# A change to a kernel

A Trainium2 kernel in Tile for eight cores. Each change is traced through the code before it is run; then its result is given, and at the end why.

## The inputs

From the reference program:

~~~python
D_MODEL = 1024
BATCH = 1
SEQ = 1024
DEPTH = 2
GRID_W = 64
CTX_LEN = 256
N_MIXERS = 2
D_RNN = 1024
RG_HEADS = 8
RG_BLOCK = D_RNN // RG_HEADS
RG_CONV = 4
RG_C = 8.0
POOL_WINDOWS = (2, 4, 8, 16)
N_POOL_GROUPS = len(POOL_WINDOWS)
POOL_GROUP = D_MODEL // N_POOL_GROUPS
D_FF = 3 * D_MODEL
FFN_CONV = 3
N_MOD = 6
N_RG_LAYERS = (DEPTH + 1) // 2
N_POOL_LAYERS = DEPTH // 2
EPS = 1e-6
kernel_name = "hybrid_rglru_pool_dit_trunk"
_drawn_inputs = setup_float32
def setup_float32(seed: int = 0) -> dict:
    key = jax.random.key(0)
    ks = iter(jax.random.split(key, 32))
    f32 = jnp.float32
    def nrm(shape, scale):
        return jax.random.normal(next(ks), shape, f32) * scale
    a0 = jax.random.uniform(next(ks), (N_RG_LAYERS, 2, D_RNN), f32, 0.9, 0.999)
    return {
        "x": nrm((BATCH, SEQ, D_MODEL), 1.0),
        "c": nrm((BATCH, D_MODEL), 1.0),
        "ctx": nrm((BATCH, CTX_LEN, D_MODEL), 1.0),
        "c_ctx": nrm((D_MODEL,), 1.0),
        "ada_w": nrm((DEPTH, D_MODEL, N_MOD * D_MODEL), 0.5 * D_MODEL ** -0.5),
        "ada_b": nrm((DEPTH, N_MOD * D_MODEL), 0.01),
        "norm_pre_mix": 1.0 + nrm((DEPTH, D_MODEL), 0.05),
        "norm_post_mix": 1.0 + nrm((DEPTH, D_MODEL), 0.05),
        "norm_pre_ffn": 1.0 + nrm((DEPTH, D_MODEL), 0.05),
        "norm_post_ffn": 1.0 + nrm((DEPTH, D_MODEL), 0.05),
        "rg_w_in": nrm((N_RG_LAYERS, D_MODEL, 2 * D_RNN), D_MODEL ** -0.5),
        "rg_conv_w": nrm((N_RG_LAYERS, RG_CONV, D_RNN), RG_CONV ** -0.5),
        "rg_conv_b": nrm((N_RG_LAYERS, D_RNN), 0.01),
        "rg_gate_a_w": nrm((N_RG_LAYERS, 2, RG_HEADS, RG_BLOCK, RG_BLOCK), RG_BLOCK ** -0.5),
        "rg_gate_a_b": nrm((N_RG_LAYERS, 2, D_RNN), 0.01),
        "rg_gate_x_w": nrm((N_RG_LAYERS, 2, RG_HEADS, RG_BLOCK, RG_BLOCK), RG_BLOCK ** -0.5),
        "rg_gate_x_b": nrm((N_RG_LAYERS, 2, D_RNN), 0.01),
        "rg_lambda": jnp.log(a0) - jnp.log1p(-a0),
        "rg_w_out": nrm((N_RG_LAYERS, D_RNN, D_MODEL), D_RNN ** -0.5),
        "pool_w": nrm((N_POOL_LAYERS, N_POOL_GROUPS, POOL_GROUP, POOL_GROUP), POOL_GROUP ** -0.5),
        "pool_b": nrm((N_POOL_LAYERS, D_MODEL), 0.01),
        "pool_scale": 1.0 + nrm((N_POOL_LAYERS, D_MODEL), 0.1),
        "ffn_w_up": nrm((DEPTH, D_MODEL, 2 * D_FF), D_MODEL ** -0.5),
        "ffn_conv_w": nrm((DEPTH, FFN_CONV, D_FF), FFN_CONV ** -0.5),
        "ffn_conv_b": nrm((DEPTH, D_FF), 0.01),
        "ffn_w_down": nrm((DEPTH, D_FF, D_MODEL), D_FF ** -0.5),
    }
def setup_float32(seed=0):
    import zlib
    import numpy as np
    out = dict(_drawn_inputs(seed))
    spreads = {}
    factors = {'ctx': 4.244,
     'norm_post_mix': 2.679,
     'norm_post_ffn': 2.917,
     'rg_conv_b': 6.093,
     'rg_gate_a_b': 39.289,
     'rg_gate_x_b': 23.543,
     'pool_b': 8.0,
     'ffn_conv_b': 8.0}
    for name, (base, spread) in spreads.items():
        noise = np.random.default_rng([zlib.crc32(name.encode()), seed]).standard_normal(out[name].shape)
        drawn = base * np.exp(spread * noise) if base else spread * noise
        out[name] = __import__('jax').numpy.asarray(drawn.astype(out[name].dtype))
    for name, factor in factors.items():
        out[name] = (out[name] * factor).astype(out[name].dtype)
    return out
def setup_inputs():
    return {k: jnp.asarray(v).astype(jnp.bfloat16) for k, v in setup_float32(0).items()}
~~~

## The kernel

This version passes the check below. Parts that the changes do not touch are left out, as marked.

~~~python
import numpy as np
import concourse.bass as bass
import concourse.tile as tile
from concourse import mybir
from concourse.libnrt import PhysicalAddress, get_dma_mask_from_physical, logical_to_physical_core_id
F32 = mybir.dt.float32
BF = mybir.dt.bfloat16
A = mybir.ActivationFunctionType
OP = mybir.AluOpType
ET = mybir.EngineType
GROUPS = [list(range(8))]
EPS = 1e-6
# ... lines 13 to 18 stand in the diff
        "ctx": (None, S8, None),
        "rg_conv_w": (None, None, S8),
        "rg_conv_b": (None, S8),
        "rg_gate_a_w": (None, None, S8, None, None),
        "rg_gate_x_w": (None, None, S8, None, None),
        "rg_gate_a_b": (None, None, S8),
        "rg_gate_x_b": (None, None, S8),
        "rg_lambda": (None, None, S8),
# ... lines 27 to 29 left out
def pool_tables():
    q = np.zeros((4, 16, 64, 16, 64), np.float32)
    ic = np.zeros((4, 1024), np.float32)
    for g, w in enumerate((2, 4, 8, 16)):
        def band(n):
            t = np.arange(n)
            lo, hi = np.clip(t - w // 2, 0, n), np.clip(t + w // 2, 0, n)
            s = np.arange(n)[:, None]
            return ((s >= lo[None]) & (s < hi[None])).astype(np.float32), (hi - lo).astype(np.float32)
        br, cr = band(16)
        bc, cc = band(64)
# ... lines 41 to 46 left out
def kernel(tc, ins, outs):
# ... lines 48 to 50 left out
    ins = {k: t[tuple(slice(None) for _ in t.shape)] for k, t in ins.items()}
# ... lines 52 to 57 left out
    pid = nc.sync.partition_id()
# ... lines 59 to 61 left out
def body(tc, nc, ins, out, tabs, pid, P):
    v, act, pe, gp, sp = nc.vector, nc.scalar, nc.tensor, nc.gpsimd, nc.sync
    def after(d, on):
        tc.add_manual_dep(
            d.ins, on.ins.name,
            mybir.DependencyInfo(mybir.DependencyClass.Sync, mybir.DependencyReason.DATA),
            reason="order")
        return d
    def pt(shape, dt, name, **kw):
        return P.tile(shape, dt, name=name, **kw)
    class Exchange:
        def __init__(self, outs_):
            self.outs = outs_
            self.cm = tc.collective(replica_groups=GROUPS, shared_outs=outs_, sems=len(outs_))
        def __enter__(self):
            self.cc = self.cm.__enter__()
            return self
        def __exit__(self, *a):
            return self.cm.__exit__(*a)
        def send(self, i, mine, **kw):
            n = self.cc.remote_dma_broadcast_einops(self.outs[i], mine, remote_sem=self.cc.sems[i], **kw)
            self.cc.wait_inc(self.cc.sems[i], n, acquire=[self.outs[i]])
    GATHER = dict(repeat="R p f -> S p R f")
    A2A = dict(rearrange="R p (S f) -> S p R f")
    ident = pt([128, 128], BF, "ident")
    ones_f = pt([128, 128], F32, "ones_f")
    ones_s = pt([128, 128], BF, "ones_s")
    mhalf = pt([128, 1], F32, "mhalf")
# ... lines 90 to 96 stand in the diff
    ada0v = ins["ada_w"][0].rearrange("(k p) n -> p k n", p=128)
    ada1v = ins["ada_w"][1].rearrange("(k p) n -> p k n", p=128)
    wiv = ins["rg_w_in"][0].rearrange("(k p) n -> p k n", p=128)
    arenaA = pt([128, 8192], BF, "arenaA", tag="wd0")
    adaA = arenaA[:, 0:2048].rearrange("p (k n) -> p k n", k=8)
    adaB = arenaA[:, 2048:6144].rearrange("p (k n) -> p k n", k=8)
    ada1 = pt([128, 8192], BF, "arenaB", tag="wd1")[:, 0:6144].rearrange("p (k n) -> p k n", k=8)
# ... lines 104 to 107 left out
        return t.rearrange("p (k n) -> p k n", k=shape[1]) if len(shape) == 3 else t
    winr = carve(0, [128, 8, 128])
    wing = carve(1024, [128, 8, 128])
    wlr = carve(2048, [128, 8, 128])
    wlg = carve(3072, [128, 8, 128])
    wc = carve(4096, [128, 8, 128])
    gw = pt([128, 4, 128], BF, "gw")
# ... lines 115 to 132 stand in the diff
    v.memset(mhalf[:], -0.5)
    v.memset(epsc[:], EPS)
    v.memset(ones_f[:], 1.0)
    v.memset(ones_s[:], 1.0)
# ... lines 137 to 143 stand in the diff
    sq = pt([128, 512], BF, "sq")
    sqb = pt([128, 512], BF, "sqb")
    xhat = pt([128, 1024], BF, "xhat")
    xT = [pt([128, 8, b - a], BF, f"xT{c}") for c, (a, b) in enumerate(CUT)]
    xall = [pt([128, 8, 8, b - a], BF, f"xall{c}") for c, (a, b) in enumerate(CUT)]
    resT = pt([128, 8, 128], BF, "resT")
    x1T = pt([128, 8, 128], BF, "x1T")
    x1 = pt([128, 1024], BF, "x1")
    x2 = None
    wup = [pt([128, 8, 1024], BF, "wup0", tag="wup0")[:, :, 0:768], pt([128, 8, 768], BF, "wup1")]
    w_out = pt([128, 8, 1024], BF, "w_out", tag="big16")
# ... lines 155 to 157 left out
    def small(name, n=1, p=128):
        return pt([p, n], F32, name)
    def by_core(t, c):
        return t.rearrange("p (r t) -> p r t", r=8)[:, :, CUT[c][0]:CUT[c][1]]
    def cols(ps, c):
        return ps[:, 0:8 * (CUT[c][1] - CUT[c][0])]
    def cols_r(ps, c):
        return cols(ps, c).rearrange("p (r i) -> p r i", r=8)
# ... lines 166 to 172 stand in the diff
        m = small(name + "_m", p=n)
        v.tensor_scalar(m[:], parts[0], parts[1], EPS, OP.add, OP.add)
        r = small(name + "_r", p=n)
        gp.tensor_tensor(r[:], m[:], mhalf[0:n, :], OP.pow)
        return r
    def prefetch(func):
        act.activation(junk[:], epsc[:], func)
    def warm(n, ps, on=None):
        for i in range(n):
            m = pe.matmul(ps[:, 0:512], lhsT=ones_s[:], rhs=wz[:], start=True, stop=True)
            if i == 0 and on is not None:
                after(m, on)
    def make_row(name, gate, gain, eng):
        gc = small(name + "_c", 8)
        eng.tensor_tensor(gc[:], gate, gain, OP.mult)
        d = pt([128, 8, 128], F32, name + "_d", tag="rowdiag")
        eng.tensor_tensor(d[:], ident[:].unsqueeze(1).to_broadcast([128, 8, 128]),
                        gc[:].unsqueeze(2).to_broadcast([128, 8, 128]), OP.mult)
        row = pt([128, 1024], F32, name)
        ps = {}
        def spread(h, ps_of):
            ps[h] = ps_of(f"{name}_p{h}")
            pe.matmul(ps[h][:], lhsT=ones_f[:], rhs=d[:, 4 * h:4 * h + 4, :], start=True, stop=True)
        def finish(h):
            act.copy(row[:, 512 * h:512 * h + 512], ps[h][:])
# ... lines 198 to 234 left out
    with tc.sbuf_pool(name="rg", bufs=1) as B, tc.psum_pool(name="smps", bufs=2) as SM:
        def bt(shape, dt, name, **kw):
            return B.tile(shape, dt, name=name, **kw)
        def sm(shape, dt, name):
            return SM.tile(shape, dt, name=name, tag="sm")
# ... lines 240 to 242 left out
        ex = Exchange([gA[:]] + [flat(xall[c]) for c in range(3)] + [flat(call)])
# ... lines 244 to 247 left out
        s0 = [small(f"x0s{h}") for h in range(2)]
        act.activation(sq[:], x_in[:, 0:512], A.Square, scale=1.0 / 32.0, accum_out=s0[0][:])
        sqd = bt([128, 512], BF, "sqd")
        v.scalar_tensor_tensor(sqd[:], x_in[:, 512:1024], 1.0 / 1024.0, x_in[:, 512:1024], OP.mult, OP.mult,
                               accum_out=s0[1][:])
# ... lines 253 to 261 left out
        v.tensor_scalar(xhat[:, 0:512], x_in[:, 0:512], rx[:], None, OP.mult)
        act.activation(xhat[:, 512:1024], x_in[:, 512:1024], A.Copy, scale=rx[:])
        xp = sm([128, 8, 128], BF, "xp")
        for fb in range(8):
            pe.transpose(xp[:, fb, :], xhat[:, 128 * fb:128 * fb + 128], ident[:])
        v.tensor_copy(xT[2][:], xp[:, :, slice(*CUT[2])])
        mps = sm([128, 2, 2], F32, "mpsA")
# ... lines 269 to 272 left out
        mA = bt([128, 4], F32, "mA")
        v.tensor_copy(mA[:], mps[:].rearrange("p i s -> p (i s)"))
        act.copy(xT[1][:], xp[:, :, slice(*CUT[1])])
        v.tensor_copy(xT[0][:], xp[:, :, slice(*CUT[0])])
        ex.send(0, mA[:], **GATHER)
        for c in (2, 1, 0):
            ex.send(1 + c, xT[c][:].rearrange("p k i -> p (k i)"), **GATHER)
        sc0 = [small(f"c0s{h}", p=32) for h in range(2)]
        for h in range(2):
# ... lines 282 to 295 stand in the diff
                        adab(0, 0, 16).unsqueeze(2).to_broadcast([128, 16, 2]), OP.add)
        acol = bt([128, 2, 8], F32, "acol")
        shb = bt([128, 2, 8], BF, "shb")
        v.scalar_tensor_tensor(acol[:, 0], mod0[:, 8:16, 0], 1.0, parA[:, 0:8], OP.add, OP.mult)
        for k in range(8):
            v.tensor_scalar(wlr[:, k, :], winr[:, k, :], acol[:, 0, k:k + 1], None, OP.mult)
        for s in range(2):
            v.tensor_copy(shb[:, s], mod0[:, 0:8, s])
        chat = bt([32, 1024], BF, "chat")
        v.tensor_scalar(chat[:], ctx_in[:], rcx[:], None, OP.mult)
        v.scalar_tensor_tensor(acol[:, 1], mod0[:, 8:16, 1], 1.0, parA[:, 0:8], OP.add, OP.mult)
        cps = sm([128, 8, 32], BF, "cps")
        cT = bt([128, 8, 32], BF, "cT")
# ... lines 309 to 311 left out
        pb = sm([128, 4], F32, "pb")
        zb = bt([128, 4], F32, "zb")
        def z_mm(c):
            for k in range(8):
                z = pe.matmul(cols(rec[c], c), lhsT=wlr[:, k, :], rhs=xall[c][:, :, k, :],
                              start=(k == 0), stop=(k == 7))
            return z
        def z_out(c):
            act.activation(by_core(rlv, c), cols_r(rec[c], c), A.Identity, bias=zb[:, 0:1])
        z_mm(2)
        for s in range(2):
            for k in range(8):
# ... lines 324 to 348 stand in the diff
                after(sp.dma_start(out=gw[:, 2 * d + j, :], in_=ins[key][0, d, 0]), z)
        z_out(1)
        z_mm(0)
        z_out(0)
        for k in range(8):
            z = pe.matmul(rec[3], lhsT=wc[:, k, :], rhs=call[:, :, k, :], start=(k == 0), stop=(k == 7))
        v.tensor_scalar(rc[:, 2:258], rec[3], zb[:, 1:2], None, OP.add)
        after(sp.dma_start(out=adaB, in_=ada0v[:, :, bass.ds(pid * 512 + 2048, 512)]), z)
        after(sp.dma_start(out=wing, in_=wiv[:, :, bass.ds(pid * 128, 128)]), z)
        for o, n, src in (
                (0, 16, ins["norm_post_mix"].rearrange("l (a b) -> (l a) b", b=128)),
                (16, 16, ins["norm_pre_ffn"].rearrange("l (a b) -> (l a) b", b=128)),
                (32, 16, ins["norm_post_ffn"].rearrange("l (a b) -> (l a) b", b=128)),
                (48, 18, ins["ffn_conv_w"].rearrange("l k (m b) -> (l k m) b", b=128)),
                (66, 6, ins["ffn_conv_b"].rearrange("l (m b) -> (l m) b", b=128))):
            after(sp.dma_start(out=rb_[o:o + n, :], in_=src), z)
# ... lines 365 to 371 stand in the diff
                          start=(k == 0), stop=(k == 3))
        act.activation(ub[:, 256:768], cv[0], A.Identity, bias=cb)
        for k in range(4):
            pe.matmul(cv[2], lhsT=dg[:, k, :], rhs=rc[:, k:k + 256], start=(k == 0), stop=(k == 3))
        v.tensor_scalar(ub[:, 768:1280], cv[1], cb, None, OP.add)
        act.activation(ub[:, 0:256], cv[2], A.Identity, bias=cb)
        v.tensor_copy(ub[:, 1280:1536], ub[:, 0:256])
        zpool.__exit__(None, None, None)
        gpool = tc.psum_pool(name="rgps", bufs=2, reuse_waits="tile")
        PS = gpool.__enter__()
        def gate_mm(d, which):
            ps = PS.tile([128, 1536], F32, name=f"gt{d}{which}", tag="big")
            base = 0 if d == 0 else 256
            cuts = (0, 512, 1024, 1280)
            for a, b in zip(cuts, cuts[1:]):
                pe.matmul(ps[:, a:b], lhsT=gw[:, 2 * d + which, :], rhs=ub[:, base + a:base + b],
                          start=True, stop=True)
            return ps
        def gate_act(ps, d, which):
            th = bt([128, 1280], BF if which else F32, f"th{d}{which}", tag=f"thi{d}" if which else "thr")
            act.activation(th[:], ps[:, 0:1280], A.Tanh, scale=0.5, bias=hb[:, 2 * which + d:2 * which + d + 1])
# ... lines 393 to 423 left out
        t0 = tanh_t(0, thr0)
# ... lines 425 to 427 left out
        t1 = tanh_t(1, thr1)
        v0 = v_of(0, q0, t0)
        q1 = q_of(1, a1, v)
        w1 = w_of(1, thi1)
        v1 = v_of(1, q1, t1)
        for k in range(8):
            pe.matmul(pb[:, 2:3], lhsT=wing[:, k, :], rhs=shb[:, 0, k:k + 1], start=(k == 0), stop=(k == 7))
        mB = bt([128, 4], F32, "mB")
        mpsB = sm([128, 4], F32, "mpsB")
        for i in range(4):
            for k in range(8):
                zB = pe.matmul(mpsB[:, i:i + 1], lhsT=adaB[:, k, 128 * i:128 * i + 128], rhs=sil[:, k:k + 1],
                               start=(k == 0), stop=(k == 7))
        gB = bt([128, 8, 4], F32, "gB")
        gM1 = bt([128, 8, 6], F32, "gM1")
        ex = Exchange([gB[:], gM1[:], gya[:]])
        ex.__enter__()
# ... lines 445 to 464 stand in the diff
        def scan_part(d, lo, hi, b, h, a, first):
            if d == 0:
                init = 0.0 if first else h[:, lo - 1:lo]
                return v.tensor_tensor_scan(h[:, lo:hi], a[:, lo:hi], b[:, lo:hi], init, OP.mult, OP.add)
            init = 0.0 if first else h[:, hi:hi + 1]
            s = slice(hi - 1, lo - 1 if lo else None, -1)
            return v.tensor_tensor_scan(h[:, s], a[:, s], b[:, s], init, OP.mult, OP.add)
        m0, m1 = (bt([128, 1280], BF, f"m{d}") for d in range(2))
        h0, h1 = (bt([128, 1280], BF, f"h{d}") for d in range(2))
        act.activation(m0[:, 0:half], v0[:, 0:half], A.Sqrt, scale=0.25)
        act.activation(m1[:, half:1280], v1[:, half:1280], A.Sqrt, scale=0.25)
        act.activation(m0[:, half:1280], v0[:, half:1280], A.Sqrt, scale=0.25)
# ... lines 477 to 488 stand in the diff
        act.copy(resT[:], xrp[:])
        gp.tensor_tensor(mod0[:, 16:48, 0], gB[:].rearrange("p r i -> p (r i)"), adab(0, 16, 32), OP.add)
# ... lines 491 to 506 stand in the diff
        def out_part(lo, hi):
            v.tensor_tensor(ysum[:, lo:hi], h0[:, 256 + lo:256 + hi], h1[:, lo:hi], OP.add)
            v.tensor_tensor(gy[:, lo:hi], ysum[:, lo:hi], gg[:, lo:hi], OP.mult)
        out_part(half, 1024)
        scan_part(1, 0, half, m1, h1, a1, False)
        out_part(0, half)
        ex.send(2, gy[:], **A2A)
# ... lines 514 to 520 stand in the diff
            tc.psum_pool(name="fps", bufs=1, reuse_waits="tile") as PS:
        def ct(shape, dt, name, **kw):
            return C.tile(shape, dt, name=name, **kw)
        def ps_up(name, shape=(128, 512), dt=F32):
# ... lines 525 to 533 stand in the diff
                 else ps_up(f"{name}y2", (128, 8, ns[h])) for h in range(3)]
            msp = [[ps_up(f"{name}ms{h}{i}", (128, ns[h])) for i in range(2)] for h in range(2)]
            msp.append([ps_up(f"{name}ms20", (128, ns[2])), None])
            hs = [slice(a, b) for a, b in CUT]
            t = [dict() for _ in range(3)]
            ex = Exchange([flat(xall[c]) for c in range(3)])
            ex.__enter__()
            def tmp(key, h):
                t[h][key] = ct([128, 8, ns[h]], BF, f"{name}{key}{h}", tag=f"st{key}{h}")
                return t[h][key]
            def mms(h, fbs):
                for fb in fbs:
                    mm(y[h], fb, *CUT[h])
            def mean(h, i, key):
                if msp[h][i] is None:
                    msp[h][i] = ps_up(f"{name}ms{h}{i}", (128, ns[h]))
                for fb in range(8):
                    pe.matmul(msp[h][i][:], lhsT=ones_s[:], rhs=t[h][key][:, fb, :], start=(fb == 0), stop=(fb == 7))
            def rs(h, i):
                l = ct([128, 64], F32, f"{name}l{h}{i}", tag=f"stl{h}{i}")[:, 0:ns[h]]
                act.activation(l, msp[h][i][:], A.Ln, bias=epsc[:])
                r = ct([128, 64], BF, f"{name}r{h}{i}", tag=f"str{h}{i}")[:, 0:ns[h]]
                act.activation(r, l, A.Exp, scale=-0.5)
                return r.unsqueeze(1).to_broadcast([128, 8, ns[h]])
            def square(key, h, src):
                return act.activation(tmp(key, h)[:], src, A.Square, scale=1.0 / 32.0)
            def gain(h):
                return v.tensor_tensor(tmp("yg", h)[:], y[h][:], gcol[:].unsqueeze(2).to_broadcast([128, 8, ns[h]]),
                                       OP.mult)
            def combine(h, r):
                tt = tmp("t", h)
                v.tensor_tensor(tt[:], t[h]["yg"][:], r, OP.mult)
                v.tensor_tensor(xnew[:, :, hs[h]], tt[:], xres[:, :, hs[h]], OP.add)
            def send(h, r):
                v.tensor_tensor(xT[h][:], xnew[:, :, hs[h]], r, OP.mult)
                ex.send(h, xT[h][:].rearrange("p k i -> p (k i)"), **GATHER)
# ... lines 570 to 578 left out
            g1 = gain(1)
# ... lines 580 to 598 left out
            def step2():
                mean(2, 1, "sb")
                send(2, rs(2, 1))
                ex.__exit__(None, None, None)
            return [step0, step1, None, step2]
        def to_tokens(src, dst, name):
            ps = ps_up(name, (128, 1024), BF)
# ... lines 606 to 608 left out
        def ffn(l, wd, load_wd, ubias, name, steps):
            wf = wup[l]
            ub = [ct([128, 1026], BF, f"{name}u{m}", tag=f"ub{m}") for m in range(3)]
            vb = [ct([128, 1024], BF, f"{name}v{m}", tag=f"vb{m}") for m in range(3)]
# ... lines 613 to 615 left out
            def up(j, c, nload):
                ps = ps_up(f"{name}up{j}{c}")
# ... lines 618 to 622 left out
            def evac(ps, j, c):
                dst = ub[j][:, 1:1025] if j < 3 else vb[j - 3][:]
# ... lines 625 to 629 left out
            def conv(m, mid=None):
                o = 66 + 3 * l + m
                c1 = ct([128, 1024], BF, f"{name}c1{m}", tag="c1", bufs=2)
# ... lines 633 to 650 left out
            for j in range(6):
# ... lines 652 to 654 left out
                steps = steps[1:]
# ... lines 656 to 658 left out
            ps = [up(j, 2, 1) for j in range(6)]
            rv = [ct([128, 8, 128], BF, f"{name}ra{m}", tag=f"ra{m}") for m in range(3)]
            with Exchange([t[:] for t in rv]) as ex:
                evac(ps[0], 0, 2)
                c0 = conv(0)
                evac(ps[1], 1, 2)
                gelu(0, c0)
                c1 = conv(1)
                evac(ps[2], 2, 2)
                gelu(1, c1)
                evac(ps[3], 3, 2)
                c2 = conv(2, lambda: glu(0, ex))
                evac(ps[4], 4, 2)
                glu(1, ex)
                gelu(2, c2)
                evac(ps[5], 5, 2)
                act.preload_act_table_set(LNEXP)
                glu(2, ex)
            return rv
        def down_tok(rv, wd, name):
            y = ps_y(name + "y")
            for m in range(3):
                for h in range(2):
                    for r in range(8):
                        i = pe.matmul(y[h][:], lhsT=rv[m][:, r, :], rhs=wd[m][:, r, 512 * h:512 * h + 512],
                                      start=(m == 0 and r == 0), stop=(m == 2 and r == 7))
# ... lines 685 to 728 stand in the diff
        rv = ffn(0, wd0, load_wd0, ubias0, "f0", steps)
        y, first = down_tok(rv, wd0, "f0")
        grp = pid // 2
        Q = pt([128, 8, 1024], BF, "Q", tag="big16")
        qv = tabs["q"][bass.ds(grp, 1)].rearrange("g (s p) n -> p (g s) n", p=128)
        for q in range(4):
            after(sp.dma_start(out=Q[:, 2 * q:2 * q + 2], in_=qv[:, 2 * q:2 * q + 2]), first)
        load_up(1, first)
        onehot = ct([128, 8], F32, "onehot")
        after(sp.dma_start(out=onehot[:], in_=tabs["oh"][bass.ds(pid, 1)].to_broadcast([128, 8])), first)
        ic = pt([128, 1024], F32, "ic", tag="rowdiag")
        after(sp.dma_start(out=ic[:], in_=tabs["ic"][bass.ds(grp, 1)].to_broadcast([128, 1024])), first)
        amod = small("amod", 8)
        v.scalar_tensor_tensor(amod[:], mcols(1, 1), 1.0, parA[:, 8:16], OP.add, OP.mult)
        wps = ps_up("wps4")
        warm(5, wps)
# ... lines 745 to 761 stand in the diff
        with Exchange([xr[:], pr[:]]) as ex:
            ex.send(0, xhat[:], **A2A)
            x2p = ps_up("x2p", (128, 8, 128), BF)
            for fb in range(8):
                pe.transpose(x2p[:, fb, :], x2[:, 128 * fb:128 * fb + 128], ident[:])
            act.copy(resT[:], x2p[:])
            warm(6, wps)
            upb1(v)
            ohm = ct([128, 8], F32, "ohm")
            asel = ct([128, 1], F32, "asel")
            v.tensor_tensor(ohm[:], onehot[:], amod[:], OP.mult)
            v.reduce_sum(asel[:], ohm[:], axis=mybir.AxisListType.X)
            gm1 = small("gm1", 8)
            v.tensor_tensor(gm1[:], mcols(1, 2), parB[:, 8:16], OP.mult)
            wd1, load_wd1 = down_pieces(1)
            pw = ct([128, 8, 256], BF, "pw")
            psc = ct([128, 1024], BF, "psc")
            pbr = ct([1, 1024], BF, "pbr")
            up_fold(1, (6, 7))
            for n, (lo, hi) in enumerate(((0, 512), (512, 896), (896, 1024))):
                ps = ps_up(f"pq{n}")[:, 0:hi - lo]
                for s in range(8):
                    i = pe.matmul(ps, lhsT=xr[:, s, :], rhs=Q[:, s, lo:hi], start=(s == 0), stop=(s == 7))
                    if n == 0 and s == 0:
                        after(sp.dma_start(out=pw[:], in_=ins["pool_w"][0].rearrange("g (k p) n -> p (g k) n", p=128)), i)
                        after(sp.dma_start(out=psc[:], in_=ins["pool_scale"].to_broadcast([128, 1024])), i)
                        after(sp.dma_start(out=pbr[:], in_=ins["pool_b"]), i)
                v.scalar_tensor_tensor(pT[:, lo:hi], ps, asel[:], ic[:, lo:hi], OP.mult, OP.mult)
            ex.send(1, pT[:], **A2A)
            wps = ps_up("wps5")
            warm(7, wps)
            pws = ct([128, 8, 256], BF, "pws")
            v.tensor_tensor(pws[:].rearrange("p (g k) n -> p g k n", k=2), pw[:].rearrange("p (g k) n -> p g k n", k=2),
                            psc[:].rearrange("p (g n) -> p g n", g=4).unsqueeze(2).to_broadcast([128, 4, 2, 256]), OP.mult)
            v.tensor_tensor(pbs[0:1, :], pbr[:], psc[0:1, :], OP.mult)
        gate3 = []
        def mm_pool(y, fb, lo, hi):
            pe.matmul(y[:, fb, :], lhsT=pbs[:, 128 * fb:128 * fb + 128], rhs=ones_s[:, lo:hi], start=True, stop=False)
            for k in range(2):
                b = 2 * (fb // 2) + k
                gate3.append(pe.matmul(y[:, fb, :], lhsT=pws[:, b, 128 * (fb % 2):128 * (fb % 2) + 128],
# ... lines 803 to 864 stand in the diff
~~~

## The check

Each version is built for the chip and then run in the instruction-level simulator with its race detector on. The run must end, and the outputs must be finite and agree with the reference within bounds. A version can fail by a data race, a semaphore race, a deadlock, NaN or inf, wrong values, a read of memory that it has not written, or a refusal by the build. The simulator fills memory that was never written with NaN and refuses most reads of bytes that still belong to an earlier tile. Tile gives a tile its slot at its first write; tiles of one tag take their slots in the order in which the code first writes them, while other ready work may be reordered; a deadlock over slots is found when the kernel is built. The race detector takes semaphore waits and drains, with what follows from them, as order. Queue order serves between TensorE's matmuls and transposes, except in the row-tile case below; on another engine it does not order a compute instruction's write after an earlier compute instruction's read, whatever the distance. It also counts as data races, when nothing orders them, two engines on one PSUM bank and 32-partition quadrant, reads included; two matmuls from different row tiles of one tiling mode into one bank and quadrant; and two Pool instructions in which different Q7 cores both read or both write the same 16 partitions, the cores being counted from each operand's start partition. A wait on an engine's compute instruction covers its earlier compute instructions. Most reads of SBUF or PSUM bytes last written under another tensor's name are refused, padding included.

## Change 1, to the kernel above

~~~diff
--- before.py
+++ after.py
@@ -13,6 +13,7 @@
 LNEXP = "natural_log_exp_and_others"
 S8 = ("core_a", "core_b", "hbm")
 CUT = ((0, 24), (24, 72), (72, 128))
+PIECE = ((0, 80), (80, 128))
 def input_shard_spec():
     return {
         "x": (None, S8, None),
@@ -90,7 +91,8 @@
     epsc = pt([128, 1], F32, "epsc")
     junk = pt([128, 1], F32, "junk")
     r0 = pt([16, 128], BF, "r0")
-    ra_ = pt([123, 128], BF, "ra_")
+    ra_ = pt([112, 128], BF, "ra_")
+    rs_ = pt([11, 128], BF, "rs_")
     rb_ = pt([72, 128], BF, "rb_")
     x_in = pt([128, 1024], BF, "x_in")
     ctx_in = pt([128, 1024], BF, "ctx_in", tag="x2")[0:32, :]
@@ -115,18 +117,18 @@
     sp.dma_start(out=x_in[:], in_=ins["x"][0])
     sp.dma_start(out=r0[0:8, :], in_=ins["c"][0].rearrange("(a b) -> a b", b=128))
     sp.dma_start(out=r0[8:16, :], in_=ins["c_ctx"].rearrange("(a b) -> a b", b=128))
+    sp.dma_start(out=ra_[0:16, :], in_=ins["norm_pre_mix"].rearrange("l (a b) -> (l a) b", b=128))
+    sp.dma_start(out=ra_[16:112, :], in_=ins["ada_b"].rearrange("l (a b) -> (l a) b", b=128))
     sp.dma_start(out=ctx_in, in_=ins["ctx"][0])
     sp.dma_start(out=adaA, in_=ada0v[:, :, bass.ds(pid * 256, 256)])
     sp.dma_start(out=winr, in_=wiv[:, :, bass.ds(pid * 128 + 1024, 128)])
     for o, n, src in (
-            (0, 16, ins["norm_pre_mix"].rearrange("l (a b) -> (l a) b", b=128)),
-            (27, 96, ins["ada_b"].rearrange("l (a b) -> (l a) b", b=128)),
-            (16, 4, ins["rg_conv_w"][0]),
-            (20, 1, ins["rg_conv_b"]),
-            (21, 2, ins["rg_gate_a_b"][0]),
-            (23, 2, ins["rg_gate_x_b"][0]),
-            (25, 2, ins["rg_lambda"][0])):
-        act.dma_start(out=ra_[o:o + n, :], in_=src)
+            (0, 4, ins["rg_conv_w"][0]),
+            (4, 1, ins["rg_conv_b"]),
+            (5, 2, ins["rg_gate_a_b"][0]),
+            (7, 2, ins["rg_gate_x_b"][0]),
+            (9, 2, ins["rg_lambda"][0])):
+        sp.dma_start(out=rs_[o:o + n, :], in_=src)
     gp.memset(ident[:], 0.0)
     gp.affine_select(out=ident[:], in_=ident[:], compare_op=OP.not_equal, fill=1.0, base=0,
                      pattern=[[-1, 128]], channel_multiplier=1)
@@ -137,7 +139,8 @@
     wz = pt([128, 512], BF, "wz")
     v.memset(wz[:], 0.0)
     act.activation(junk[:], epsc[:], A.Tanh)
-    parA = pt([128, 123], F32, "parA")
+    parA = pt([128, 112], F32, "parA")
+    parS = pt([128, 11], F32, "parS")
     parB = pt([128, 72], F32, "parB")
     sil = pt([128, 16], BF, "sil")
     silv = sil[:].rearrange("p (s k) -> p k s", s=2)
@@ -166,7 +169,7 @@
     def halves(t):
         return [t[:, 0:512], t[:, 512:1024]]
     def adab(l, o, n):
-        return parA[:, 27 + 48 * l + o:27 + 48 * l + o + n]
+        return parA[:, 16 + 48 * l + o:16 + 48 * l + o + n]
     def mcols(l, j):
         return mod0[:, 8 * j:8 * j + 8, 0] if l == 0 else mod1[:, 8 * j:8 * j + 8]
     def pool_rstd(parts, n, name):
@@ -282,14 +285,12 @@
             act.activation((sq, sqb)[h][0:32, :], ctx_in[:, 512 * h:512 * h + 512], A.Square, scale=1.0 / 32.0,
                            accum_out=sc0[h][:])
         rcx = pool_rstd([sc0[0][:], sc0[1][:]], 32, "c0")
-        p1 = sm([128, 123], BF, "p1")
+        p1 = sm([128, 112], BF, "p1")
         wps = zt("wps")
-        pe.transpose(p1[:], ra_[:], ident[0:123, 0:123])
+        pe.transpose(p1[:], ra_[:], ident[0:112, 0:112])
         v.tensor_copy(parA[:], p1[:])
-        warm(7, wps)
+        warm(6, wps)
         spl = bt([128, 2], F32, "spl")
-        act.activation(spl[:], parA[:, 25:27], A.Softplus, scale=-1.0)
-        prefetch(A.Tanh)
         rl = bt([128, 1027], BF, "rl")
         rc = bt([128, 259], BF, "rc")
         v.tensor_tensor(mod0[:, 0:16, :], gA[:].rearrange("p r (i s) -> p (r i) s", s=2),
@@ -324,25 +325,30 @@
                 pe.matmul(pb[:, s:s + 1], lhsT=winr[:, k, :], rhs=shb[:, s, k:k + 1], start=(k == 0), stop=(k == 7))
         for fb in range(8):
             pe.transpose(cps[:, fb, :], chat[:, 128 * fb:128 * fb + 128], ident[0:32, 0:32])
+        p2 = sm([128, 11], BF, "p2")
+        pe.transpose(p2[:], rs_[:], ident[0:11, 0:11])
         v.tensor_copy(zb[:, 0:2], pb[:, 0:2])
         v.tensor_copy(cT[:], cps[:])
+        v.tensor_copy(parS[:], p2[:])
         ex.send(4, cT[:].rearrange("p k i -> p (k i)"), **GATHER)
         ex.__exit__(None, None, None)
         for k in range(8):
             v.tensor_scalar(wc[:, k, :], winr[:, k, :], acol[:, 1, k:k + 1], None, OP.mult)
         cl = bt([128, 2], F32, "cl")
         cln = bt([128, 2], F32, "cln")
-        v.tensor_scalar(cl[:], spl[:], 4.0, None, OP.mult)
-        v.tensor_scalar(cln[:], spl[:], -4.0, None, OP.mult)
         hb = bt([128, 4], F32, "hb")
-        v.tensor_scalar(hb[:], parA[:, 21:25], 0.5, None, OP.mult)
+        v.tensor_scalar(hb[:], parS[:, 5:9], 0.5, None, OP.mult)
         dg = bt([128, 4, 128], BF, "dg")
         for k in range(4):
-            v.tensor_scalar(dg[:, k, :], ident[:], parA[:, 16 + k:17 + k], None, OP.mult)
+            v.tensor_scalar(dg[:, k, :], ident[:], parS[:, k:k + 1], None, OP.mult)
         for t, n in ((rl, 1027), (rc, 259)):
             v.memset(t[:, 0:2], 0.0)
             v.memset(t[:, n - 1:n], 0.0)
         z_out(2)
+        act.activation(spl[:], parS[:, 9:11], A.Softplus, scale=-1.0)
+        prefetch(A.Tanh)
+        v.tensor_scalar(cl[:], spl[:], 4.0, None, OP.mult)
+        v.tensor_scalar(cln[:], spl[:], -4.0, None, OP.mult)
         z = z_mm(1)
         for d in range(2):
             for j, key in enumerate(("rg_gate_a_w", "rg_gate_x_w")):
@@ -365,7 +371,7 @@
         load_up(0, z)
         cv = [zt("cv0"), zt("cv1"), rec[1][:, 0:256]]
         ub = bt([128, 1536], BF, "ub")
-        cb = parA[:, 20:21]
+        cb = parS[:, 4:5]
         for n in range(2):
             for k in range(4):
                 pe.matmul(cv[n], lhsT=dg[:, k, :], rhs=rl[:, k + 512 * n:k + 512 * n + 512],
@@ -445,20 +451,26 @@
         act.copy(mB[:], mpsB[:])
         ex.send(0, mB[:], **GATHER)
         wov = ins["rg_w_out"][0].rearrange("(k p) n -> p k n", p=128)
+        for q in range(2):
+            after(sp.dma_start(out=ada1[:, 4 * q:4 * q + 4], in_=ada1v[:, 4 * q:4 * q + 4, bass.ds(pid * 768, 768)]), zB)
         for q in range(4):
             after(sp.dma_start(out=w_out[:, 2 * q:2 * q + 2, :], in_=wov[:, 2 * q:2 * q + 2, :]), zB)
         gpt = PS.tile([128, 1536], F32, name="gps", tag="big")
         gps = [gpt[:, 512 * c:512 * c + 512] for c in range(3)]
         for c in range(3):
             for k in range(8):
-                zg = pe.matmul(cols(gps[c], c), lhsT=wlg[:, k, :], rhs=xall[c][:, :, k, :], start=(k == 0), stop=(k == 7))
-        for q in range(2):
-            after(sp.dma_start(out=ada1[:, 4 * q:4 * q + 4], in_=ada1v[:, 4 * q:4 * q + 4, bass.ds(pid * 768, 768)]), zg)
+                pe.matmul(cols(gps[c], c), lhsT=wlg[:, k, :], rhs=xall[c][:, :, k, :], start=(k == 0), stop=(k == 7))
         xrp = sm([128, 8, 128], BF, "xrp")
         for fb in range(8):
             pe.transpose(xrp[:, fb, :], x_in[:, 128 * fb:128 * fb + 128], ident[:])
         pB = sm([128, 72], BF, "pB")
         pe.transpose(pB[:], rb_[:], ident[0:72, 0:72])
+        mm1 = bt([128, 6], F32, "mm1")
+        mps1 = PS.tile([128, 512], F32, name="mps1", tag="big")
+        for i in range(6):
+            for k in range(8):
+                pe.matmul(mps1[:, i:i + 1], lhsT=ada1[:, k, 128 * i:128 * i + 128], rhs=sil[:, k:k + 1],
+                          start=(k == 0), stop=(k == 7))
         half = 640
         def mul_w(d, lo, hi, b, w, eng=v):
             eng.tensor_tensor(b[:, lo:hi], b[:, lo:hi], w[:, lo:hi], OP.mult)
@@ -477,12 +489,14 @@
         act.activation(m1[:, 0:half], v1[:, 0:half], A.Sqrt, scale=0.25)
         v.tensor_copy(zb[:, 2:3], pb[:, 2:3])
         act.copy(parB[:], pB[:])
+        act.copy(mm1[:], mps1[:, 0:6])
         mul_w(0, 0, half, m0, w0)
         scan_part(0, 0, half, m0, h0, a0, True)
         mul_w(1, half, 1280, m1, w1, gp)
         mul_w(0, half, 1280, m0, w0)
         scan_part(0, half, 1280, m0, h0, a0, False)
         mul_w(1, 0, half, m1, w1, gp)
+        ex.send(1, mm1[:], **GATHER)
         gg = bt([128, 1024], BF, "gg")
         for c in range(3):
             act.activation(by_core(gg[:], c), cols_r(gps[c], c), A.Gelu_apprx_tanh, bias=zb[:, 2:3])
@@ -491,16 +505,10 @@
         ubias0, upb0 = up_bias(0, shift_col(0), sm([128, 512], F32, "ub0"))
         upb0(act)
         Gf, Gf_spread, Gf_done = make_row("Gf0", mcols(0, 5), parB[:, 32:40], gp)
-        mm1 = bt([128, 6], F32, "mm1")
-        mps1 = PS.tile([128, 512], F32, name="mps1", tag="big")
-        for i in range(6):
-            for k in range(8):
-                pe.matmul(mps1[:, i:i + 1], lhsT=ada1[:, k, 128 * i:128 * i + 128], rhs=sil[:, k:k + 1],
-                          start=(k == 0), stop=(k == 7))
-        act.copy(mm1[:], mps1[:, 0:6])
-        ex.send(1, mm1[:], **GATHER)
+        for h in range(2):
+            Gf_spread(h, lambda n: sm([128, 512], F32, n))
         wps = PS.tile([128, 1536], F32, name="wps2", tag="big")
-        warm(7, wps)
+        warm(2, wps)
         scan_part(1, half, 1280, m1, h1, a1, True)
         ysum = bt([128, 1024], BF, "ysum")
         gy = bt([128, 1024], BF, "gy")
@@ -514,7 +522,11 @@
         ex.__exit__(None, None, None)
         gp.tensor_tensor(mod1[:], gM1[:].rearrange("p r i -> p (r i)"), adab(1, 0, 48), OP.add)
         sh1 = shift_col(1)
+        Gf_done(0)
+        Gf_done(1)
         act.preload_act_table_set(LNEXP)
+        gm = small("gm0", 8)
+        v.tensor_tensor(gm[:], mcols(0, 2), parB[:, 0:8], OP.mult)
         up_fold(0, ())
         gpool.__exit__(None, None, None)
     with tc.sbuf_pool(name="ffn", bufs=1, reuse_waits="tile") as C, \
@@ -525,9 +537,6 @@
             return PS.tile(list(shape), dt, name=name, tag="up", bufs=6)
         def ps_y(name, shape=(128, 512)):
             return [PS.tile(list(shape), F32, name=f"{name}{h}", tag="y", bufs=2) for h in range(2)]
-        def rsq(dst, src, bias):
-            act.activation(dst, src, A.Ln, bias=bias)
-            act.activation(dst, dst, A.Exp, scale=-0.5)
         def stage_feat(name, mm, gcol, xres, xnew, loads, fill):
             ns = [b - a for a, b in CUT]
             y = [PS.tile([128, 8, ns[h]], F32, name=f"{name}y{h}", tag="y", bufs=2) if h < 2
@@ -685,44 +694,15 @@
                         if m == 0 and h == 0 and r == 0:
                             first = i
             return y, first
-        def rms_tok(parts, name):
-            s = [small(f"{name}{h}") for h in range(2)]
-            parts[0](s[0])
-            e = small(name + "e")
-            v.tensor_scalar(e[:], s[0][:], EPS, None, OP.add)
-            parts[1](s[1])
-            r = small(name + "r")
-            act.activation(r[:], s[1][:], A.Ln, bias=e[:])
-            act.activation(r[:], r[:], A.Exp, scale=-0.5)
-            return r
-        def stage_tok(name, y, row, xres, xnew, post=None):
-            yg = ct([128, 1024], F32, name + "yg", tag="yg")
-            def part(h):
-                def f(s):
-                    i = act.activation((sq, sqb)[h][:], y[h][:], A.Square, scale=1.0 / 32.0, accum_out=s[:])
-                    after(v.tensor_tensor(halves(yg)[h], y[h][:], halves(row)[h], OP.mult), i)
-                return f
-            r = rms_tok([part(0), part(1)], name + "y")
-            for h in range(2):
-                v.scalar_tensor_tensor(halves(xnew)[h], halves(yg)[h], r[:], halves(xres)[h], OP.mult, OP.add)
-                if post is not None:
-                    post(h)
-        gm = small("gm0", 8)
-        v.tensor_tensor(gm[:], mcols(0, 2), parB[:, 0:8], OP.mult)
         gate1 = []
         def mm_out(y, fb, lo, hi):
             for r in range(8):
                 gate1.append(pe.matmul(y[:, fb, :], lhsT=w_out[:, r, 128 * fb:128 * fb + 128],
                                        rhs=gya[:, r, lo:hi], start=(r == 0), stop=(r == 7)))
         wd0, load_wd0 = down_pieces(0)
-        steps = stage_feat("T1", mm_out, gm, resT, x1T, lambda: load_wd0(2, gate1[0]),
-                           lambda: [Gf_spread(h, ps_up) for h in range(2)])
+        steps = stage_feat("T1", mm_out, gm, resT, x1T, lambda: load_wd0(2, gate1[0]), lambda: None)
         def step4():
             to_tokens(x1T, x1, "x1p")
-        def step2():
-            Gf_done(0)
-            Gf_done(1)
-        steps[2] = step2
         steps.append(step4)
         pbs = ct([128, 1024], BF, "pbs")
         gp.memset(pbs[:], 0.0)
@@ -745,17 +725,32 @@
         ub1, upb1 = up_bias(1, sh1, ps_up("ub1"))
         warm(5, wps)
         x2 = pt([128, 1024], BF, "x2", tag="x2")
-        s2 = [small(f"x2s{h}") for h in range(2)]
-        def post2(h):
-            act.activation((sq, sqb)[h][:], halves(x2)[h], A.Square, scale=1.0 / 32.0, accum_out=s2[h][:])
-        stage_tok("T2", y, Gf, x1, x2, post2)
-        e2 = small("e2")
-        v.tensor_scalar(e2[:], s2[0][:], EPS, None, OP.add)
-        r2 = small("r2")
-        act.activation(r2[:], s2[1][:], A.Ln, bias=e2[:])
-        act.activation(r2[:], r2[:], A.Exp, scale=-0.5)
-        v.tensor_scalar(xhat[:, 0:512], x2[:, 0:512], r2[:], None, OP.mult)
-        act.activation(xhat[:, 512:1024], x2[:, 512:1024], A.Copy, scale=r2[:])
+        yg = ct([128, 1024], F32, "T2yg", tag="yg")
+        sy, sx = ([small(f"T2s{n}{h}") for h in range(2)] for n in "yx")
+        for h in range(2):
+            i = act.activation((sq, sqb)[h][:], y[h][:], A.Square, scale=1.0 / 32.0, accum_out=sy[h][:])
+            after(v.tensor_tensor(halves(yg)[h], y[h][:], halves(Gf)[h], OP.mult), i)
+            if h == 0:
+                ey = small("T2ey")
+                v.tensor_scalar(ey[:], sy[0][:], EPS, None, OP.add)
+        def rstd(name, src, bias):
+            r = small(name)
+            act.activation(r[:], src, A.Ln, bias=bias)
+            act.activation(r[:], r[:], A.Exp, scale=-0.5)
+            return r
+        r = rstd("T2r", sy[1][:], ey[:])
+        t0 = ct([128, 512], BF, "T2t", tag="T2t")
+        act.activation(t0[:], halves(yg)[0], A.Copy, scale=r[:])
+        v.scalar_tensor_tensor(halves(x2)[1], halves(yg)[1], r[:], halves(x1)[1], OP.mult, OP.add)
+        v.tensor_tensor(halves(x2)[0], t0[:], halves(x1)[0], OP.add)
+        act.activation(sqb[:], halves(x2)[1], A.Square, scale=1.0 / 32.0, accum_out=sx[1][:])
+        v.scalar_tensor_tensor(sq[:], halves(x2)[0], 1.0 / 1024.0, halves(x2)[0], OP.mult, OP.mult,
+                               accum_out=sx[0][:])
+        ex_ = small("T2ex")
+        act.activation(ex_[:], sx[1][:], A.Identity, bias=epsc[:])
+        r2 = rstd("T2r2", sx[0][:], ex_[:])
+        v.tensor_scalar(xhat[:, 0:768], x2[:, 0:768], r2[:], None, OP.mult)
+        act.activation(xhat[:, 768:1024], x2[:, 768:1024], A.Copy, scale=r2[:])
         xr = ct([128, 8, 128], BF, "xr")
         pr = ct([128, 8, 128], BF, "pr")
         pT = ct([128, 1024], BF, "pT")
@@ -803,62 +798,92 @@
                                        rhs=pr[:, b, lo:hi], start=False, stop=(k == 1)))
         steps = stage_feat("T3", mm_pool, gm1, resT, x1T, lambda: load_wd1(2, gate3[0]),
                            lambda: warm(5, ps_up("wps6")))
+        ev = [pt([128, 8, 1024], BF, "ev0", tag="big16"), pt([128, 8, 1024], BF, "ev1", tag="wup0")]
+        xres = (x1, x2)
+        def step4():
+            for h, (lo, hi) in enumerate(PIECE):
+                gp.memset(ev[h][0:hi - lo], 0.0)
+                ps = ps_up(f"x3p{h}", (128, 1024), BF)
+                for fb in range(8):
+                    pe.transpose(ps[0:hi - lo, 128 * fb:128 * fb + 128], x1T[:, fb, lo:hi], ident[:])
+                act.copy(xres[h][0:hi - lo, :], ps[0:hi - lo, :])
+        steps.append(step4)
         rv = ffn(1, wd1, load_wd1, ub1, "f1", steps)
         gm3 = small("gm3", 8)
         v.tensor_tensor(gm3[:], mcols(1, 5), parB[:, 40:48], OP.mult)
-        y = ps_y("y4", (128, 8, 64))
-        msp = [ps_up(f"ms4{h}", (128, 64)) for h in range(2)]
+        np_ = [hi - lo for lo, hi in PIECE]
+        y = [[t[:, 0:4 * np_[0]].rearrange("p (k i) -> p k i", k=4) for t in ps_y("y4")],
+             [ps_up(f"y4b{g}")[:, 0:4 * np_[1]].rearrange("p (k i) -> p k i", k=4) for g in range(2)]]
+        ms = [ps_up(f"ms4{h}", (128, 1)) for h in range(2)]
+        xop = [[ps_up(f"xo0{g}", (128, 512), BF) for g in range(2)], None]
         def clear(h):
-            pe.matmul(y[h][:].rearrange("p k i -> p (k i)"), lhsT=wz[:, 0:128], rhs=wz[:], start=True, stop=False)
+            for g in range(2):
+                pe.matmul(y[h][g].rearrange("p k i -> p (k i)"), lhsT=wz[:, 0:128], rhs=wz[:, 0:4 * np_[h]],
+                          start=True, stop=False)
         def down(h, m, fbs):
             for fb in fbs:
                 for r in range(8):
-                    pe.matmul(y[h][:, fb, :], lhsT=wd1[m][:, r, 128 * fb:128 * fb + 128],
-                              rhs=rv[m][:, r, 64 * h:64 * h + 64], start=False, stop=(m == 2 and fb == 7 and r == 7))
-        yg4, xo, xT4 = {}, {}, {}
-        ev0 = pt([128, 8, 1024], BF, "ev0", tag="big16")[0:64]
-        ev1 = pt([128, 8, 1024], BF, "ev1", tag="wup0")[0:64]
+                    pe.matmul(y[h][fb // 4][:, fb % 4, :], lhsT=wd1[m][:, r, 128 * fb:128 * fb + 128],
+                              rhs=rv[m][:, r, slice(*PIECE[h])], start=False,
+                              stop=(m == 2 and fb % 4 == 3 and r == 7))
         def head(h):
-            s_ = ct([128, 1024], BF, f"T4sa{h}", tag="c1", bufs=2)[:, 0:512].rearrange("p (k i) -> p k i", k=8)
-            i = act.activation(s_, y[h][:], A.Square, scale=1.0 / 32.0)
-            yg4[h] = ct([128, 1024], BF, f"T4yg{h}", tag="g", bufs=2)[:, 0:512].rearrange("p (k i) -> p k i", k=8)
-            xT4[h] = ct([128, 1024], BF, f"T4x{h}", tag=f"vb{h}")[:, 0:512].rearrange("p (k i) -> p k i", k=8)
-            after(v.tensor_tensor(yg4[h], y[h][:], gm3[:].unsqueeze(2).to_broadcast([128, 8, 64]), OP.mult), i)
-            return s_
-        def mean4(h, s_):
+            n = 8 * np_[h]
+            fold = lambda t: t[:, 0:n].rearrange("p (k i) -> p k i", k=8)
+            sa = fold(ct([128, 1024], BF, f"T4sa{h}", tag="c1", bufs=2))
+            yg_ = fold(ct([128, 1024], BF, f"T4yg{h}", tag="g", bufs=2))
+            def gain(g):
+                return v.tensor_tensor(yg_[:, 4 * g:4 * g + 4], y[h][g],
+                                       gm3[:, 4 * g:4 * g + 4].unsqueeze(2).to_broadcast([128, 4, np_[h]]), OP.mult)
+            def square(g):
+                return act.activation(sa[:, 4 * g:4 * g + 4], y[h][g], A.Square, scale=1.0 / 32.0)
+            s0 = square(0)
+            g1 = gain(1)
+            after(square(1), g1)
+            after(gain(0), s0)
+            return sa, yg_
+        def finish(h, sa, yg_):
+            n = np_[h]
+            if xop[h] is None:
+                xop[h] = [PS.tile([128, 512], BF, name=f"xo{h}{g}", tag="y", bufs=2) for g in range(2)]
             for fb in range(8):
-                pe.matmul(msp[h][:], lhsT=ones_s[:], rhs=s_[:, fb, :], start=(fb == 0), stop=(fb == 7))
-            l_ = ct([128, 64], F32, f"T4l{h}", tag=f"stl{h}0")
-            act.activation(l_[:], msp[h][:], A.Ln, bias=epsc[:])
-            r_ = ct([128, 64], BF, f"T4r{h}", tag=f"str{h}0")
-            act.activation(r_[:], l_[:], A.Exp, scale=-0.5)
-            v.tensor_tensor(yg4[h], yg4[h], r_[:].unsqueeze(1).to_broadcast([128, 8, 64]), OP.mult)
-            v.tensor_tensor(xT4[h], yg4[h], x1T[:, :, 64 * h:64 * h + 64], OP.add)
-        def tokens4(h):
-            xo[h] = (x1, x2)[h][0:64, :]
-            for q in range(2):
-                ps = ps_up(f"xo{h}{q}", (128, 1024), BF)
-                for fb in range(4):
-                    pe.transpose(ps[0:64, 128 * fb:128 * fb + 128], xT4[h][:, 4 * q + fb, :], ident[:])
-                (act.copy, v.tensor_copy)[q](halves(xo[h])[q], ps[0:64, 0:512])
-        ov = out[0].rearrange("(r h p) n -> h p r n", r=8, h=2)
-        with Exchange([ev0, ev1]) as ex:
-            def collect(h):
-                tokens4(h)
-                ex.send(h, xo[h], **GATHER)
-                sp.dma_start(out=ov[h], in_=(ev0, ev1)[h])
-            clear(0)
-            down(0, 0, range(8))
-            down(0, 1, range(8))
-            clear(1)
-            down(1, 0, range(4))
-            down(0, 2, range(8))
-            s_ = head(0)
-            down(1, 0, range(4, 8))
-            mean4(0, s_)
-            down(1, 1, range(8))
-            collect(0)
-            down(1, 2, range(8))
-            s_ = head(1)
-            mean4(1, s_)
-            collect(1)
+                pe.matmul(ms[h][0:n, :], lhsT=sa[:, fb, :], rhs=ones_s[:, 0:1], start=(fb == 0), stop=(fb == 7))
+            for g in (1, 0):
+                for k in range(4):
+                    pe.transpose(xop[h][g][0:n, 128 * k:128 * k + 128], yg_[:, 4 * g + k, :], ident[:])
+            r = small(f"T4r{h}")[0:n, :]
+            act.activation(r, ms[h][0:n, :], A.Ln, bias=epsc[0:n, :])
+            act.activation(r, r, A.Exp, scale=-0.5)
+            xo = ct([128, 1024], BF, f"T4x{h}", tag=f"vb{h}")[0:n, :]
+            xr_ = halves(xres[h][0:n, :])
+            t1 = ct([128, 512], BF, f"T4t{h}", tag="T2t")[0:n, :]
+            act.activation(t1, xop[h][1][0:n, :], A.Copy, scale=r)
+            v.scalar_tensor_tensor(halves(xo)[0], xop[h][0][0:n, :], r, xr_[0], OP.mult, OP.add)
+            v.tensor_tensor(halves(xo)[1], t1, xr_[1], OP.add)
+            return xo
+        clear(0)
+        clear(1)
+        for m in range(3):
+            down(0, m, range(8))
+        part = head(0)
+        down(1, 0, range(6))
+        xo = [finish(0, *part)]
+        down(1, 0, range(6, 8))
+        down(1, 1, range(8))
+        down(1, 2, range(8))
+        xo.append(finish(1, *head(1)))
+        dst = [ev[h][0:np_[h]] for h in range(2)]
+        with tc.collective(replica_groups=GROUPS, shared_outs=dst, sems=2) as cc:
+            for arm in tc.SwitchCoreId([ET.Pool], n=256):
+                rank = arm.logical % 8
+                phys = [logical_to_physical_core_id(arm.logical - rank + q, arm.node_id_4, trn_type="TRN2")
+                        for q in range(8)]
+                mask = [get_dma_mask_from_physical(p, phys[0]) for p in phys]
+                to = PhysicalAddress.from_phys(phys[0])
+                for h in range(2):
+                    cc.remote_dma(dst[h][:, rank], xo[h], remote_sem=cc.sems[h], pid=to.pnc,
+                                  routing_id=to.rid, dma_engine_mask=mask[rank])
+                    if rank == 0:
+                        cc.wait_inc(cc.sems[h], sum(bin(m).count("1") for m in mask), acquire=[dst[h]])
+            ov = out[0].rearrange("(r t) n -> t r n", r=8)
+            for h in range(2):
+                sp.dma_start(out=ov[slice(*PIECE[h])], in_=dst[h])
~~~

### Trace

1. Hunks in order.
 - `PIECE` is added.
 - `ra_` shrinks to 112 rows; `rs_` [11,128] is new.
 - Their loads move to the `sp` queue.
 - `parA` has 112 columns, `parS` 11; `adab` base goes from 27 to 16.
 - `p1` shrinks; Softplus is taken out there.
 - `p2` (tag `sm`) fills `parS`; `hb`, `dg` and Softplus read it; `cb` follows.
 - The `ada1` load follows `zB`; `mps1` (tag `big`), its copy and `send(1)` move earlier.
 - `Gf_spread` takes `sm` banks; `Gf_done` and `gm` enter the rg block.
 - `rsq`, `rms_tok` and `stage_tok` go; T2 is inlined with tag `T2t`.
 - A new `step4` in layer 1 writes `ev` and `x1`/`x2`.
 - The last stage uses pieces of 80 and 48 tokens, and one core gathers the result.

2. Parameter tables. `ra_[0:16]` and `ra_[16:112]` fill 16+96=112 rows. `rs_` gets 0-3, 4, 5-6, 7-8, 9-10: all 11. For `adab(1, 0, 48)` the slice is 16+48=64 to 112, the end of `parA`. `parS[:, 5:9]` is gate a then gate x, matching old 21:25; `parS[:, 9:11]` is lambda, old 25:27; `parS[:, k:k + 1]` and 4:5 are the conv weights and bias, old 16+k and 20. The printed reads agree.

3. Odd transpose width. `p2` has 11 BF columns. The Trainium skill's PSUM page says a 2-byte transpose writes word pairs, and an odd count zeroes the half-word after the last. Columns 0-10 stay right and only they are copied to `parS`. Column 11 belongs to nothing that is read.

4. `sm` slots (bufs=2). First writes run `pb`, `cps`, `p2`. `pb` stays live until `v.tensor_copy(zb[:, 2:3], pb[:, 2:3])`, far below. Can `p2` get a slot? It needs the one of `cps`, freed by `v.tensor_copy(cT[:], cps[:])`, which is written after the `p2` transpose. That copy needs only the `cps` transposes, on another engine, and precedes `parS` on DVE. No cycle. Next come `mpsB` (freed by `act.copy(mB...)`) and `xrp` in that slot, and `pB` in the slot of `pb` once the `zb` copy is done.

5. Softplus order. `spl` is now written after `z_out(2)`, then `cl` and `cln` read it on DVE. All three follow the `parS` copy; the visible first need for `cl` is in the gate part, later. The Tanh prefetch remains after it.

6. Early `ada1`. The load formerly waited for `zg`, the last reader of `wlg`. Does `ada1` overlap `wlg`? `ada1` is a slice of a tile "arenaB" that is bound to no name, so `carve` cannot cut from that tile by name. Lines 104 to 107 with the body of `carve` are left out, yet an overlay on `ada1` has no handle to be made from except `ada1` itself, whose shape is already three-dimensional. `adaA` and `adaB` are in `arenaA`, another tag. No conflict appears in print.

7. `big` slots (bufs=2, three banks each; with two `sm` banks that is 8). `gps` takes one, `mps1` the other after the last gate tile is evacuated. `act.copy(mm1[:], mps1[:, 0:6])` stands before the Gelu, so `wps2` takes `mps1`'s slot. On PE the `mps1` matmuls come after the `pB` transpose, which needs the `zb` copy; that copy needs `pb[:, 2:3]`, whose matmuls are earlier. No loop. `send(1)` keeps its place between 0 and 2 on every core, and semaphore 1 still belongs to `gM1`.

8. `Gf_spread` in `sm`. After `ub0` two tiles `Gf0_p0` and `Gf0_p1` take both slots until `Gf_done`. Predecessors are released by `act.copy(resT...)`, `act.copy(parB...)`, and `upb0(act)`, all written before. No printed `sm` tile is asked for between `Gf_spread` and `Gf_done`. In layer 0 `steps[2]` is now None, but T3 already passed the same None through `ffn`, so that list form is handled.

9. T2. Square of `y[0]` on ACT, then the DVE multiply ordered by `after(..., i)`; same for h=1. While ACT reads `y[1]`, DVE reads `y[0]`: separate banks. `ey` = sum0+EPS, and Ln takes sum1 with that bias: ln of mean plus EPS. `ex_` = sum1+EPS, then Ln of sum0 with it: the same total. `t0` = yg·r in half 0, then plus `x1`; half 1 is fused. DVE squares use 1/1024, ACT (1/32)². The split 768/256 covers `xhat`. Legal operands.

10. New `step4`. `ev[0]` follows `Q` in `big16`, whose last reads are the `pq` matmuls before `ffn(1)`; `ev[1]` follows `wup0`, read last in layer 0. `x3p0` transposes `x1T[:, fb, 0:80]` into rows 0-79, `x3p1` 80:128 into rows 0-47. `x1` and `x2` were last read in T2 and in the `x2p` transposes, so overwriting rows is an ordinary WAR. Both copies land in the names later read as `xres`.

11. Final PSUM. Tag `y`: `y40`, `y41`, each 4·80=320 fp32 (1280 bytes, one bank). Tag `up`: `y4b0`, `y4b1` (192 columns), `ms40`, `xo01`/`xo00`, `ms41`: six tiles for six bufs. `xo1` takes tag `y` after `head(0)` has read `y4`. `clear` has start=True over all columns in use of each bank, then every `down` is start=False; trips m=0 fb=0, m=1 fb=5 (bank 1, index 1) and m=2 fb=7 land inside. The zero region is one bank, and each bank holds only its own group.

12. Bank sharing in `head`: ACT squares bank 0 while DVE gains bank 1; `after(square(1), g1)` and `after(gain(0), s0)` swap them. In `finish`, ACT reads `xop[h][1]` and DVE `xop[h][0]`: two banks, neither under PE, as all transposes of a bank precede its read by data dependence.

13. Values. `ms` = `sa`ᵀ·ones gives [n,1] with the token on the partition, already over 1024. `r` scales rows after the transpose, and residual rows use the same tokens. `t1` is in slot `T2t` with the same shape. Rows 0:n only are read everywhere.

14. Gather. `remote_dma(dst[h][:, rank], xo[h], ...)` moves [n,1024] to `phys[0]` only; rank 0 waits for the sum of the bits in all eight masks, one term per sender. Rank 0 waits on piece 0 before sending piece 1, but no sender waits on rank 0's piece 1. Each piece has its own semaphore, so increments cannot mix. `acquire=[dst[h]]` stands before `sp.dma_start(out=ov...)`.

15. Can a remote write meet rank 0's memset? The memset precedes the collective on every core with `shared_outs=dst`, and a collective's ready signals are awaited by its peers. Other cores store their zeros from the memset, which is initialised memory. Their own `out` then holds zeros: would that count as wrong? Which core's output is compared does not appear in print; the result is complete on core 0, token 128·rank + t by `"(r t) n -> t r n"`. The memset shows no unwritten read arises.

16. Weighing. No certain fault came out of the traced lines. The riskiest new access is the one-core store of `dst[h]`, closed on core 0 by the `wait_inc` with `acquire=[dst[h]]` and elsewhere by `gp.memset(ev[h][0:hi - lo], 0.0)`. What remains open is whether outputs of other cores are compared, and the per-engine increment count. The forecast is a pass.

Verdict before the run: it passes the check (chance of passing: 73 in 100).

### Result

The version passed the check.

## Why change 1 passed

A near version read memory that it had not written, or went out of bounds:

~~~text
concourse.bass_interp.WorkerFailure: Worker process crashed during simulation: 1 (exit code 1), 2 (exit code 1), 3 (exit code 1), 4 (exit code 1), 5 (exit code 1), 6 (exit code 1), 7 (exit code 1), 8 (exit code 1)
Worker 1 raised RuntimeError: Attempt to read data for sbuf tensor spl_252 (id: 59) accessed memory that's uninitialized
(The other workers' errors are in this exception's `raised`, and on stderr.)
~~~

From that version to this one:

~~~diff
--- before.py
+++ after.py
@@ -345,9 +345,9 @@
             v.memset(t[:, 0:2], 0.0)
             v.memset(t[:, n - 1:n], 0.0)
-        v.tensor_scalar(cl[:], spl[:], 4.0, None, OP.mult)
-        v.tensor_scalar(cln[:], spl[:], -4.0, None, OP.mult)
         z_out(2)
         act.activation(spl[:], parS[:, 9:11], A.Softplus, scale=-1.0)
         prefetch(A.Tanh)
+        v.tensor_scalar(cl[:], spl[:], 4.0, None, OP.mult)
+        v.tensor_scalar(cln[:], spl[:], -4.0, None, OP.mult)
         z = z_mm(1)
         for d in range(2):
~~~

The place that the near version broke is the delayed Softplus. `spl` used to be written early, next to the copy into `parA`. Now lambda arrives in `rs_`, reaches `parS` through `v.tensor_copy(parS[:], p2[:])`, and only then does `act.activation(spl[:], parS[:, 9:11], A.Softplus, scale=-1.0)` write `spl`, after `z_out(2)`.

Its two readers must be written below that activation. In this version `v.tensor_scalar(cl[:], spl[:], 4.0, None, OP.mult)` and the `cln` line stand after `prefetch(A.Tanh)`, so each is a read after a write, and Tile makes DVE wait for the activation.

The near version kept both lines above `z_out(2)`. Tile takes dependencies from the order in which the code writes accesses. A read traced before the only write therefore gets no wait on it; the later activation is merely held behind the read. The message names the tensor, `spl_252`, and says that it is uninitialized. These two reads are the only lines that differ between the versions. The rule that decides is the check's refusal of unwritten memory together with Tile's traced order.

The gather to one core also holds: each piece has its own semaphore, and `acquire=[dst[h]]` makes core 0's later store wait for the count.

On a chip. No chip run of this version is shown, and a pass in the simulator leaves that open.

The trace in hindsight. Step 5 decided it: it found `spl` written before `cl` and `cln` read it, the very order the near version breaks. Step 16 nevertheless named the one-core store as the riskiest access.

Step 14, "Rank 0 waits on piece 0 before sending piece 1", is false: `cc.wait_inc` by default executes nothing and holds no engine; it delays core 0's later accesses to `dst[h]`.

Step 9's "While ACT reads `y[1]`, DVE reads `y[0]`" has no fault, and the 112 and 11 rows of step 2 and the 320 columns of step 11 recount correctly. Step 5's "the visible first need for `cl`" is not in print: no line shown uses `cl` after it is written. Steps 6 and 8 rested partly on left-out lines too (`carve`, and how `ffn` treats None).

The pass settles that the zeros which the other cores store, and the announced counts, do not fail the check.

To carry over. When a producer is moved later in a Tile kernel, find every reader of its output and confirm each is written below the new place, since a read traced before the first write gets no wait on it.
